# A change to a kernel

A Trainium2 kernel in raw Bass. Each change is traced through the code before it is run; then its result is given, and at the end why.

## The inputs

From the reference program:

~~~python
D_MODEL = 1024
BATCH = 1
SEQ = 1024
DEPTH = 2
GRID_W = 64
CTX_LEN = 256
NORM_EPS = 1e-6
ROPE_BASE = 10000.0
Q_BLOCK = 128
MLA_HEADS = 6
MLA_Q_RANK = 256
MLA_KV_RANK = 128
MLA_NOPE = 64
MLA_ROPE = 32
MLA_V = 64
MLA_WIDTH = MLA_HEADS * MLA_V
MLA_SCALE = (MLA_NOPE + MLA_ROPE) ** -0.5
SWA_HEADS = 6
SWA_KV_HEADS = 2
SWA_REP = SWA_HEADS // SWA_KV_HEADS
SWA_HEAD_DIM = 64
SWA_WINDOW = 128
SWA_WIDTH = SWA_HEADS * SWA_HEAD_DIM
SWA_SCALE = SWA_HEAD_DIM ** -0.5
CONV_CH = 256
CONV_K = 3
MIX_WIDTH = MLA_WIDTH + SWA_WIDTH + CONV_CH
IN_SPLITS = (MLA_Q_RANK, MLA_KV_RANK, MLA_ROPE, SWA_WIDTH, SWA_KV_HEADS * SWA_HEAD_DIM, SWA_KV_HEADS * SWA_HEAD_DIM, CONV_CH, CONV_CH, CONV_CH)
IN_WIDTH = sum(IN_SPLITS)
N_EXPERTS = 16
EXPERT_FF = 512
EC_CAPACITY_FACTOR = 2
N_MOD = 6
DEPTH_2 = 1
CHUNK = 64
PLE_DIM = 256
ROPE_THETA = 10000.0
GLA_HEADS = 4
GLA_WIDTH = D_MODEL // 2
GLA_DK = GLA_WIDTH // 2 // GLA_HEADS
GLA_DV = GLA_WIDTH // GLA_HEADS
GLA_GATE_RANK = 16
def setup_inputs(seed=0):
    out = dict(first_inputs(seed))
    for name, value in second_inputs(seed + 1).items():
        if name != "x":
            out[name + "_2"] = value
    return out
def setup_inputs(seed=0):
    import zlib
    import numpy as np
    out = dict(_drawn_inputs(seed))
    spreads = {}
    factors = {'norm1_g': 4.116,
     'mla_q_norm_g': 8.0,
     'mla_kv_norm_g': 8.0,
     'swa_sink': 8.0,
     'norm2_g': 4.761,
     'b_a_2': 2.957,
     'lam_q2_2': 8.0,
     'lam_k2_2': 8.0,
     'norm_ple_2': 3.056}
    for name, (base, spread) in spreads.items():
        noise = np.random.default_rng([zlib.crc32(name.encode()), seed]).standard_normal(out[name].shape)
        drawn = base * np.exp(spread * noise) if base else spread * noise
        out[name] = __import__('jax').numpy.asarray(drawn.astype(out[name].dtype))
    for name, factor in factors.items():
        out[name] = (out[name] * factor).astype(out[name].dtype)
    return out
~~~

## The kernel

This version passes the check below. Parts that the changes do not touch are left out, as marked.

~~~python
from contextlib import ExitStack, contextmanager
import math
import numpy as np
import concourse.bass as bass
from concourse import mybir
F32 = mybir.dt.float32
F32R = mybir.dt.float32r
BF16 = mybir.dt.bfloat16
U32 = mybir.dt.uint32
I32 = mybir.dt.int32
ALU = mybir.AluOpType
ACT = mybir.ActivationFunctionType
AX = mybir.AxisListType
P = 128
D = 1024
KD = D // P
NCTX, NLAT = 256, 1024
NT = NCTX + NLAT
TT = NT // P
CT = NCTX // P
# ... lines 21 to 23 left out
CAP_L, CAP_C = 2 * NLAT // NE, 2 * NCTX // NE
# ... lines 25 to 36 left out
ARENA = 50000
SEL0 = ARENA - 160
# ... lines 39 to 44 left out
        self.eng, self.sem, self.n, self.base = eng, sem, 0, 0
# ... lines 46 to 49 left out
class Kernel:
    def __init__(self, nc, ctx, aps, columns):
        self.nc, self.a, self.v = nc, aps, columns
        dram = lambda name, *shape: nc.dram_tensor(name, shape, F32, kind="Internal").ap()
        self.parked = dram("parked", P, KD, NT)
# ... lines 55 to 58 left out
        self.psum = ctx.enter_context(nc.psum_tensor("psum", [P, 8 * 512], F32))
        self.bank = [self.psum[:, 512 * b:512 * (b + 1)] for b in range(8)]
        self.pools = [[ctx.enter_context(nc.semaphore(f"stage{k}_{i}")) for i in range(48)] for k in range(2)]
        self.swdge = [[ctx.enter_context(nc.semaphore(f"rows{l}_{i}")) for i in range(11)] for l in range(LAYERS)]
# ... lines 63 to 66 left out
        self.ones = const("ones", [P, P])
# ... lines 68 to 79 left out
    def at(self, off, *shape, dt=F32):
        n = math.prod(shape)
        assert off + n <= ARENA, (off, shape)
        for r0, r1 in ((XT0, HT0), (HT0, PR0), (PR0, ARENA)):
            if dt == F32 and r0 <= off and off + n <= r1:
                start, size = r0, r1 - r0
                break
        else:
            head = off % 8
            start, size = off - head, head + n
        key = (start, size, dt)
        if dt != F32 or key not in self.tensors:
            name = f"words{start}_{len(self.tensors)}"
            self.tensors[key if dt == F32 else name] = t = self.nc.alloc_sbuf_tensor_at(
                name, [P, size], dt, offset=self.arena_at + 4 * start)
        else:
            t = self.tensors[key]
        v = t[:, off - start:off - start + n]
        if len(shape) == 2:
            v = v.rearrange("p (a b) -> p a b", a=shape[0])
        if len(shape) == 3:
            v = v.rearrange("p (a b c) -> p a b c", a=shape[0], b=shape[1])
        return v
    def part(self, off, *shape):
        return self.at(off, *shape, dt=F32R)
    def keep_busy(self, pe, n, bank=7):
        for _ in range(n):
# ... lines 107 to 109 left out
    def stage(self):
        nc = self.nc
        mine, before = self.pools[self.turn % 2], self.pools[(self.turn + 1) % 2]
        left = list(mine)
# ... lines 114 to 125 left out
def linear(k, M, KT, chunks, w_tile, rhs, evac, engines, wide=P, wring=FREE0, before=None, more=None):
    C = len(chunks)
    ring = k.at(wring, 2, KT * wide)
    with k.stage() as (block, sem):
        loaded, full, free = sem(2), sem(2 * C), sem(2 * C)
        own = {"act": sem(), "dve": sem()}
# ... lines 132 to 189 left out
def pick(T, m, t0, n, rows=slice(0, P)):
# ... lines 191 to 197 left out
class Modulation:
    GROUPS, G = 12, 4
    def __init__(self, k, l, sem, ring, rows, banks, columns, groups, slots=4):
# ... lines 201 to 203 left out
        self.loaded, self.made, self.taken, self.turned, self.own = sem(slots), sem(), sem(), sem(), sem()
# ... lines 205 to 209 left out
    def multiply_one(self, pe, x):
        k, j = self.k, x % self.slots
        pe.wait_ge(self.loaded[j], 16 * (x // self.slots) + 16)
        for kt in range(KD):
            part = slice(32 * (kt % 4), 32 * (kt % 4) + 32)
# ... lines 215 to 235 left out
        at = l * 6 * KD
# ... lines 237 to 247 left out
        self.m, self.first, self.n = m, first, len(m.range)
# ... lines 249 to 316 left out
class Norm:
    def __init__(self, k, sem, src, dst, KT, chunks, gain, shift, at_, width=D, each=False, parts=None,
                 parked=None, banks=range(8)):
        self.k, self.src, self.dst, self.gain, self.shift, self.width = k, src, dst, gain, shift, width
        self.parts, self.parked, self.banks = parts, parked, banks
# ... lines 322 to 327 left out
        self.squared, self.summed, self.own, self.biased, self.rooted, self.scaled = [sem() for _ in range(6)]
        self.hi_set, self.even_set, self.odd_set, self.shifted = [sem() for _ in range(4)]
# ... lines 330 to 351 left out
        for c, (t0, n, kts) in enumerate(work):
# ... lines 353 to 358 left out
        for c, (t0, n, kts) in enumerate(self.work if self.parts else []):
# ... lines 360 to 381 left out
        for c, (t0, n, kts) in enumerate(self.work):
# ... lines 383 to 398 left out
    def begin(self, pe):
# ... lines 400 to 404 left out
class Parts:
    def __init__(self, k, sem, src, KT, chunks, parts):
        self.src, self.KT, self.chunks, self.parts = src, KT, chunks, parts
        self.hi_set, self.even_set, self.odd_set = sem(), sem(), sem()
    def rest(self, eng, c, kt):
        t0, n = self.chunks[c]
# ... lines 411 to 416 left out
        for c, (t0, n) in enumerate(self.chunks):
# ... lines 418 to 420 left out
        for c, (t0, n) in enumerate(self.chunks):
# ... lines 422 to 425 left out
        for c, (t0, n) in enumerate(self.chunks):
            for kt in range(0, self.KT, 2):
                self.rest(dve, c, kt)
    def begin(self, pe):
        pass
def norm(k, src, dst, KT, chunks, gain, shift, at_=FREE0, width=D, each=False):
# ... lines 432 to 438 left out
    def __init__(self, k, sem, src, chunks, gain, parts, ring, r, banks, first=None, width=D, slots=8, place=lambda c, kt: KD * c + kt + 1):
# ... lines 440 to 442 left out
        self.first = first
        self.sums_of, self.linked = 2 if first else 1, None
        self.hi_set, self.lo_set, self.squared, self.paired, self.summed, self.meaned, self.rooted, self.r_set, self.own = [sem() for _ in range(9)]
    def his(self, act, c, kts):
        t0, n = self.chunks[c]
# ... lines 448 to 450 left out
        t0, n = self.chunks[c]
# ... lines 452 to 456 left out
        t0, n = self.chunks[c]
# ... lines 458 to 465 left out
        for c, (t0, n) in enumerate(self.chunks):
# ... lines 467 to 471 left out
        t0, n = self.chunks[c]
# ... lines 473 to 481 left out
        t0, n = self.chunks[c]
        dve.wait_ge(self.summed, KD // 2 * self.sums_of * (c + 1))
        bank = lambda w: self.k.bank[self.banks[self.sums_of * c + w]][:, 0:n]
# ... lines 485 to 497 left out
        t0, n = self.chunks[c]
# ... lines 499 to 503 left out
        t0, n = self.chunks[c]
# ... lines 505 to 603 left out
def split_linear(k, M, KT, chunks, w_tile, x, evac, engines, wring, make=None, before=None, beside=None, whi=None, wide=P):
    C, W = len(chunks), KT * wide
    raw, lo = k.at(wring, 2, W), k.part(wring, 2, W)
    hi = k.part(wring + 2 * W if whi is None else whi, 2, W)
    with k.stage() as (block, sem):
        loaded, full, free = sem(2), sem(2 * C), sem(2 * C)
        w_hi, w_lo, pre = sem(), sem(), sem()
        own = {"act": sem(), "dve": sem()}
# ... lines 612 to 681 left out
CKV, KR, SK, SVT, CQ, SQ, CB, CC, CU = 0, 1, 2, 3, 4, 6, 9, 11, 13
SV0 = FREE0
TAB0 = SV0 + 2 * NT
def prepare(k, l, with_ctx):
    PR = k.at(PR0, 15, NT)
    MIX = k.at(HT0, KD, NT)
    SV = k.at(SV0, NT // P * 2, P)
# ... lines 689 to 695 left out
    with k.stage() as (block, sem):
        ld, swapped, used, tfull, own, z, y = [sem() for _ in range(7)]
# ... lines 698 to 730 left out
        def _(dve):
# ... lines 732 to 746 left out
            for f in range(2):
                dve.wait_ge(z, 2)
                for n, (t0, ln) in enumerate(seq):
# ... lines 750 to 753 left out
                    ins = dve.scalar_tensor_tensor(yy[:, t0:t0 + ln - 1], zz[:, t0 + 1:t0 + ln], taps(2, f),
# ... lines 755 to 757 left out
def window_attention(k, l, with_ctx):
    PR, MIX, SV = k.at(PR0, 15, NT), k.at(HT0, KD, NT), k.at(SV0, NT // P * 2, P)
    sink = k.negsink[:, 6 * l:6 * l + 6]
    prev, nxt, idb = (k.bmask[:, n * P:(n + 1) * P] for n in range(3))
    NB, H, WIDE = NLAT // P, 6, 72
    o = XT0
    keys, klo = k.part(o, 2, NT), k.part(o + 2 * NT, 2, NT)
# ... lines 765 to 771 left out
    pt = k.at(TAB0 + 1280, 2, 5, P)
    mx, nb, es = k.at(o, 64), k.at(o + 64, 64), k.at(o + 128, 2, 8)
    assert o + 144 <= HT0
    blocks = ([(0, c) for c in range(CT)] if with_ctx else []) + [(1, b) for b in range(NB)]
    units = [(kind, b, h) for kind, b in blocks for h in range(H)]
    N = len(units)
# ... lines 778 to 781 left out
    half = lambda g: slice(64 * g, 64 * g + 64)
    sums = lambda n: k.bank[6 + n % 2][:, 0:H * WIDE].rearrange("p (h c) -> p h c", c=WIDE)
    with k.stage() as (block, sem):
        k_hi, k_lo, q_hi, q_lo, s_full, nb_set, p_set, sk_set, own = [sem() for _ in range(9)]
        t_full, pt_a, pt_b, pv_done, args_set, o_out, blank, backed, placed = [sem() for _ in range(9)]
# ... lines 787 to 862 left out
        def _(act):
            def keys_of(n):
                t0, nt = pieces[n]
                for g in range(2):
                    for r in (g, 1 - g):
                        ins = act.activation(keys[half(r), g, t0:t0 + nt], PR[half(g), SK, t0:t0 + nt], ACT.Copy)
                    ins.then_inc(k_hi, 1)
            def queries(n):
# ... lines 871 to 873 left out
                for g in range(2):
                    act.activation(qs[g][half(g), n % 2, :, :], PR[half(g), SQ:SQ + 3, t0:t0 + P], ACT.Copy).then_inc(q_hi, 1)
            def exps(u):
# ... lines 877 to 880 left out
                act.activation(pr[:, u % 2, 0:n], k.psum[:, 1024 * (u % 2):1024 * (u % 2) + n], ACT.Exp,
                               bias=nb[:, u:u + 1], scale=SWA_SCALE).then_inc(p_set, 1)
# ... lines 883 to 891 left out
            for u in range(N):
                if u + 1 < N:
# ... lines 894 to 898 left out
                act.activation(pt[:, u % 2, 0:n, :], k.bank[4][:, 0:n * P].rearrange("p (a b) -> p a b", b=P), ACT.Copy).then_inc(pt_a, 1)
# ... lines 900 to 904 left out
        def _(dve):
            link = Links(dve, own)
            def keys_of(n):
                t0, nt = pieces[n]
                for g in range(2):
                    dve.wait_ge(k_hi, 2 * n + g + 1)
                    dve.tensor_tensor(klo[half(g), g, t0:t0 + nt], PR[half(g), SK, t0:t0 + nt], keys[half(g), g, t0:t0 + nt].bitcast(F32),
                                      ALU.subtract).then_inc(k_lo, 1)
            def queries(n):
                t0 = tokens(*blocks[n])
                for g in range(2):
                    dve.wait_ge(q_hi, 2 * n + g + 1)
                    dve.tensor_tensor(qs[g][half(1 - g), n % 2, :, :], PR[half(g), SQ:SQ + 3, t0:t0 + P],
                                      qs[g][half(g), n % 2, :, :].bitcast(F32), ALU.subtract).then_inc(q_lo, 1)
            def maxima(u):
                h = units[u][2]
                dve.wait_ge(s_full, u + 1)
                n = tiles(u) * P
                link(dve.reduce_max(mx[:, u:u + 1], k.psum[:, 1024 * (u % 2):1024 * (u % 2) + n], AX.X))
                dve.tensor_scalar(nb[:, u:u + 1], mx[:, u:u + 1], -SWA_SCALE, sink[:, h:h + 1], ALU.mult, ALU.min).then_inc(nb_set, 1)
            def arguments(n):
                dve.wait_ge(nb_set, H * (n + 1))
                dve.tensor_tensor(es[:, n % 2, 0:H], nb[:, H * n:H * (n + 1)], sink, ALU.subtract).then_inc(args_set, 1)
            def outputs(n):
                e = es[:, n % 2, 0:H]
                per_head = e.rearrange("p (h a) -> p h a", a=1)
                dve.wait_ge(sk_set, n + 1)
                dve.wait_ge(pv_done, H * (n + 1))
                if n >= 2:
                    dve.wait_ge(backed, n - 1)
                link(dve.tensor_tensor(per_head, sums(n)[:, :, 64:65], per_head, ALU.add))
                link(dve.reciprocal(e, e))
                dve.tensor_tensor(heads[:, n % 2], sums(n)[:, :, 0:64], per_head.to_broadcast([P, H, 64]), ALU.mult).then_inc(o_out, 1)
            def place(n):
                t0 = tokens(*blocks[n])
                dve.wait_ge(backed, n + 1)
                dve.tensor_copy(MIX[:, 3:6, t0:t0 + P], k.bank[6 + n % 2][:, 0:3 * P].rearrange("p (f c) -> p f c", c=P)).then_inc(placed, 1)
# ... lines 942 to 948 left out
            for u in range(N):
                if tiles(u) > 4:
# ... lines 951 to 953 left out
                    dve.tensor_copy(pt[:, u % 2, 4, :], k.bank[5][:, 0:P]).then_inc(pt_b, 1)
                if u + 2 < N:
# ... lines 956 to 958 left out
                if u > H:
                    if u % H == 1:
                        outputs(u // H - 1)
# ... lines 962 to 965 left out
            outputs(N // H - 1)
            place(N // H - 1)
KT0, V0 = PR0 + 6 * NT, PR0 + 12 * NT
MLA_ROW = 96
def latent_projections(k, l, with_ctx):
    PR = k.at(PR0, 15, NT)
    QT, KT, V = k.at(XT0, 6, NT), k.at(KT0, 6, NT), k.at(V0, NT // P * 6, P)
# ... lines 973 to 981 left out
    upto = lambda eng, x: sum(takes(eng, y) for y in range(x + 1))
    with k.stage() as (block, sem):
# ... lines 984 to 1008 left out
        def values(eng, t, bank):
            return copy(eng, V[:, 6 * t:6 * t + 6, 0:64], bank[:, 0:384].rearrange("p (a b) -> p a b", b=64))
        @block.scalar
        def _(act):
            for x, (kind, m, t0, n) in enumerate(items):
                if not takes("act", x):
                    continue
                bank = k.bank[x % 8]
                act.wait_ge(full, x + 1)
                if kind == "k":
                    ins = act.activation(KT[0:64, 2 * m, t0:t0 + n], bank[0:64, 0:n], ACT.Copy)
                elif kind == "q":
                    r = slice(0, 64 if x in rotated else 96)
                    ins = act.activation(QT[r, m, t0:t0 + n], bank[r, 0:n], ACT.Copy)
                    if t0 == latents[0][0]:
                        act.activation(KT[64:96, m, :], PR[64:96, KR, :], ACT.Copy)
                else:
                    ins = values(act, m, bank)
                ins.then_inc(out["act"], 1)
            act.wait_ge(ready, len(rotated))
        @block.vector
        def _(dve):
            for x, (kind, m, t0, n) in enumerate(items):
                if not takes("dve", x):
                    continue
                bank = k.bank[x % 8]
                dve.wait_ge(full, x + 1)
                if kind == "k":
                    dve.tensor_copy(KT[0:64, 2 * m + 1, t0:t0 + n], bank[64:P, 0:n]).then_inc(out["dve"], 1)
                elif kind == "q":
                    y, s = rotated.index(x), slice(t0 - NCTX, t0 - NCTX + n)
                    if y == 0:
                        dve.wait_ge(tab_in, 16)
                    dve.tensor_tensor(QT[64:96, m, t0:t0 + n], bank[64:96, 0:n], table[64:96, s], ALU.mult).then_inc(turned, 1)
                    if y >= 3:
                        dve.wait_ge(ready, y - 2)
                    dve.tensor_tensor(tmp[64:96, y % 3, :], bank[96:P, 0:n], table[96:P, s], ALU.mult).then_inc(out["dve"], 1)
                else:
                    values(dve, m, bank).then_inc(out["dve"], 1)
        @block.gpsimd
        def _(pool):
            pool.memset(V[:, :, 64:P], 1.0).then_inc(ones_set, 1)
            pool.wait_ge(ones_set, 1)
            for y, x in enumerate(rotated):
                kind, m, t0, n = items[x]
                pool.wait_ge(turned, y + 1)
                pool.wait_ge(out["dve"], upto("dve", x))
# ... lines 1056 to 1070 stand in the diff
        units += [(h, NCTX + 512 * g, 512, NT // P) for g in range(2)]
    N = len(units)
    steps = [(u, t) for u in range(N) for t in range(units[u][3])]
    begin = [steps.index((u, 0)) for u in range(N)] + [len(steps)]
    def parts_of(u):
        h, t0, n, keys = units[u]
# ... lines 1077 to 1083 stand in the diff
        return range(u + 1, min(u + 2 if u + 1 < N and units[u + 1][3] > CT else u + 3, N))
    def share(u, t):
        mine = ahead(u)
        if not mine:
            return range(0)
        lo, hi, last = upto[mine[0]], upto[mine[-1] + 1], units[u][3] - 2
        cut = lambda x: lo + min(hi - lo, -(-(hi - lo) * min(x, last) // last))
        return range(cut(t), cut(t + 1))
    ripe = lambda u: max(units[u][3] - 2, 1)
    opening = 2 if with_ctx else 1
# ... lines 1094 to 1100 stand in the diff
            def rough(p):
                u, q, c0, n = pieces[p]
# ... lines 1103 to 1111 stand in the diff
                if u:
                    pe.wait_ge(m_row, u)
                n = units[u][2]
                pe.matmul(k.bank[M_BANK][:, 0:n], k.ones[:, :].bitcast(F32R), flat(spread[:, u % 2, 0:n // P, :]),
                          start=True, stop=True).then_inc(m_full, 1)
            def exact(x):
                u, t = steps[x]
                h, t0, n, keys = units[u]
                if t == 0:
                    pe.wait_ge(m_row, u + 1)
                    pe.wait_ge(lo_set, 2 * h + 2)
                if x >= 2:
                    pe.wait_ge(p_set, x - 1)
                to, key = k.bank[C_BANK[x % 2]][:, 0:n], slice(t * P, (t + 1) * P)
# ... lines 1126 to 1154 stand in the diff
                if h >= 2:
                    act.wait_ge(c_full, begin[first_of[h - 1]])
                first = 0 if with_ctx else NCTX
                act.activation(k_hi[0:96, h % 2, :], KT[0:96, h, :], ACT.Copy).then_inc(hi_set, 1)
                act.activation(q_hi[0:96, h % 2, first:NT], QT[0:96, h, first:NT], ACT.Copy).then_inc(hi_set, 1)
            def shift_row(u):
# ... lines 1161 to 1177 stand in the diff
                if t == ripe(u) and u + 1 < N:
# ... lines 1179 to 1201 stand in the diff
                    if cuts > 1:
                        link(dve.reduce_max(mx[:, u % 3, 0:queries], pm[:, u % 3, 0:queries, 0:cuts], AX.X))
                    m = mx[:, u % 3, 0:queries]
                    link(dve.tensor_scalar(m, m if cuts > 1 else pm[:, u % 3, 0:queries, 0], -1.0, None, ALU.mult))
                    if u >= 2:
                        dve.wait_ge(m_full, u - 1)
                    each = lambda v: v.to_broadcast([P, queries, P])
                    dve.tensor_tensor(spread[:, u % 2, 0:queries, :], each(k.ident.rearrange("p (a c) -> p a c", a=1)),
                                      each(m.rearrange("p (q a) -> p q a", a=1)), ALU.mult).then_inc(m_set, 1)
# ... lines 1211 to 1242 stand in the diff
        sp.dma_start(XT, k.a["x"] if l == 0 else k.parked).then_inc(pre, 16)
    chunks = ALL if with_ctx else LAT
    parts = token_parts(k, PR0, HT0)
    rest = lambda sem: BesideTiles(Modulation(k, 0, sem, PR0 + KD * NT, FREE0 + 6 * D, (6,), 7, range(6, 12), slots=2), 1)
    residual(k, KD, KD, chunks, lambda m: tile_of(k.a["w_o"][l], m), parts, lambda m, t0: mod(k, l, 2, m, t0), parked,
             make=lambda sem: Parts(k, sem, MIX, KD, chunks, parts), beside=rest if l == 0 else None)
def mod(k, l, part, m, t0):
    s = 1 if t0 < NCTX else 0
    col = l * 6 * KD + part * KD + m
    return k.mods[:, col, s:s + 1] if isinstance(col, int) else flat(k.mods[:, sl(col), s:s + 1])
def residual(k, M, KT, chunks, w_tile, rhs, gate, before=None, wring=FREE0, make=None, put=None, beside=None):
    XT = k.at(XT0, KD, NT)
    def evac(eng, m, t0, n, bank, link, free, pre):
        if before and isinstance(m, int) and m == 0:
            eng.wait_ge(pre, 16)
        x = pick(XT, m, t0, n)
        g = gate(m, t0) if gate else None
        if g is None:
            eng.tensor_tensor(put(m, t0, n) if put else x, bank[:, 0:n], x, ALU.add).then_inc(free, 1)
        else:
            eng.scalar_tensor_tensor(x, bank[:, 0:n], g, x, ALU.mult, ALU.add).then_inc(free, 1)
    split_linear(k, M, KT, chunks, w_tile, rhs, evac, ["dve"] * len(chunks), wring, make=make, before=before, beside=beside)
def token_parts(k, hi, lo, stride=NT, t1=0):
    h, l = k.part(hi, KD, stride), k.part(lo, KD, NT)
    return (lambda kt, t0, n: h[:, kt, t0 - t1:t0 - t1 + n]), (lambda kt, t0, n: l[:, kt, t0:t0 + n])
def norm_and_park(k, parts, XT, chunks, gain, shift, at_, banks):
    made = {}
    def make(sem):
        made["parked"] = sem()
        made["norm"] = Norm(k, sem, XT, XT, KD, chunks, gain, shift, at_, parts=parts, parked=made["parked"], banks=banks)
        return made["norm"]
    def park(sp, pre):
        t0 = chunks[0][0]
# ... lines 1276 to 1278 left out
def project_in(k, l, with_ctx):
    X, PR, MIX = k.at(XN0, KD, NT), k.at(PR0, 15, NT), k.at(HT0, KD, NT)
    xhi, xlo = k.part(HT0, KD, NT + 2), k.part(XT0, KD, NT + 2)
    col = lambda t: t if t < NCTX else t + 2
    parts = [lambda kt, t0, n, x=x: x[:, kt, col(t0):col(t0) + n] for x in (xhi, xlo)]
    SV = k.at(SV0, NT // P * 2, P)
    o = SV0 + 2 * NT
    r = k.at(o, NT)
    raw, wlo, whi = k.at(o + NT, 2, D), k.part(o + NT, 2, D), k.part(o + NT + 2 * D, 2, D)
    tmp, zeros, bias = k.at(o + NT + 4 * D, NLAT), k.at(SEL0 - D, D), k.at(o + NT + 4 * D + NLAT, 15, 2)
    assert o + NT + 4 * D + NLAT + 30 <= SEL0 - D
# ... lines 1290 to 1301 left out
    first = 0 if with_ctx else NCTX
    q_parts = [(0, NCTX), (NCTX, 512), (NCTX + 512, 512)] if with_ctx else [(NCTX, 512), (NCTX + 512, 512)]
    at = {m: n for n, m in enumerate(order)}
    KV_SUMS, TURN, Q_SUMS = 3, 5, 6
    last = 3 * ((M - 1) % 2) + 2
    acc = k.moe[l] if with_ctx else k.moe[l][NCTX:NT, :]
    shifts = k.mods[:, l * 6 * KD:l * 6 * KD + KD, :]
    with k.stage() as (block, sem):
        loaded, full, free, w_hi, w_lo = sem(2), sem(6), sem(6), sem(), sem()
        ready, shifted, tables_in, parked = sem(), sem(), sem(), sem()
# ... lines 1312 to 1315 left out
        S = Scaled(k, sem, lambda kt, t0, n: X[:, kt, t0:t0 + n], ALL, gain, parts, PR0, r, (6, 7, 6), slots=16,
                   place=lambda c, kt: 2 * kt + c + 1 if c < 2 else 2 * KD + kt + 1)
        @block.sync
        def _(sp):
            for n in range(M):
# ... lines 1321 to 1323 left out
                if n == 1 and l:
                    sp.dma_start(k.parked, X).then_inc(parked, 16)
                if n == 2:
                    sp.wait_ge(S.lo_set, 3 * KD)
# ... lines 1328 to 1330 left out
                    for to, name in ((table, "kr_table"), (cos, "swa_cos"), (sin, "swa_sin")):
                        sp.dma_start(to, k.a[name]).then_inc(tables_in, 16)
        @block.tensor
        def _(pe):
            k.keep_busy(pe, 22)
            def sums(n):
                if n in (KV_SUMS, KV_SUMS + 1):
                    pe.wait_ge(kv_sq, 1)
                    if n == KV_SUMS:
                        for c in (1, 2):
                            t0, nt = ALL[c]
                            pe.matmul(k.bank[5 + c][:, 0:nt], k.ones[:, :], square[:, t0:t0 + nt], start=True, stop=True).then_inc(kv_sum, 1)
                    else:
                        pe.wait_ge(kv_mean, 2)
                        pe.matmul(k.bank[6][:, 0:NCTX], k.ones[:, :], square[:, 0:NCTX], start=True, stop=True).then_inc(kv_sum, 1)
# ... lines 1346 to 1355 left out
                if n in (Q_SUMS, Q_SUMS + 1):
                    pe.wait_ge(q_sq, 2)
                    for c, (t0, nt) in enumerate(q_parts):
                        if (c < 2) != (n == Q_SUMS):
                            continue
# ... lines 1361 to 1364 left out
                        for f, q in enumerate((square, square2)):
                            mm = pe.matmul(k.bank[6 + c % 2][:, 0:nt], k.ones[:, :], q[:, t0:t0 + nt], start=(f == 0), stop=(f == 1))
                        mm.then_inc(q_sum, 1)
            for n in range(M):
# ... lines 1369 to 1372 left out
                for c, (c0, nc) in enumerate(cols[n]):
# ... lines 1374 to 1376 left out
                    for kt in range(KD):
                        if n == 0 and c == 0:
                            pe.wait_ge(S.lo_set, 2 * kt + 2)
                        if n == 0 and c == 1:
                            pe.wait_ge(S.lo_set, 2 * KD + kt + 1)
                        w, out = slice(kt * P, (kt + 1) * P), k.bank[b][:, 0:nc]
                        pe.matmul(out, whi[:, j, w], xhi[:, kt, c0:c0 + nc], start=(kt == 0), stop=False)
                        pe.matmul(out, whi[:, j, w], xlo[:, kt, c0:c0 + nc], start=False, stop=False)
                        mm = pe.matmul(out, wlo[:, j, w], xhi[:, kt, c0:c0 + nc], start=False, stop=(kt == KD - 1))
# ... lines 1386 to 1391 left out
        def _(pool):
# ... lines 1393 to 1395 left out
            t = acc.shape[0] // P
            pool.dma_start(acc.rearrange("(t p) n -> p t n", p=P),
# ... lines 1398 to 1406 left out
            pool.tensor_tensor(MIX[:, 6, first:NT], PR[:, CU, first:NT], PR[:, CB, first:NT], ALU.mult).then_inc(z, 1)
            pool.wait_ge(zeroed, 16)
        @block.scalar
        def _(act):
            def split(n):
# ... lines 1412 to 1414 left out
                act.activation(whi[:, n % 2, :], raw[:, n % 2, :], ACT.Copy).then_inc(w_hi, 1)
# ... lines 1416 to 1422 left out
            def extra(n):
# ... lines 1424 to 1431 left out
                if n == TURN:
                    for g in range(3):
                        act.wait_ge(turned, g + 1)
                        nt = min(4, NT // P - 4 * g)
                        act.activation(SV[:, 8 * g:8 * g + 2 * nt, 0:64], k.bank[6 + g % 2][:, 0:nt * P].rearrange("p (a b) -> p a b", b=64), ACT.Copy).then_inc(own_sv, 1)
# ... lines 1437 to 1464 left out
        def _(dve):
# ... lines 1466 to 1469 left out
            def take(n):
# ... lines 1471 to 1473 left out
                for c, (c0, nc) in enumerate(cols[n]):
# ... lines 1475 to 1485 left out
                    ins = dve.tensor_tensor(PR[:, m, t0:t0 + nc - skip], bank[:, skip:nc], r[:, t0:t0 + nc - skip], ALU.mult)
# ... lines 1487 to 1496 left out
            def turn(m):
                dve.wait_ge(ready, at[m] + 1)
                x = PR[:, m, NCTX:NT]
                for g in range(4):
                    a, b = slice(32 * g, 32 * g + 32), slice(32 * (g ^ 1), 32 * (g ^ 1) + 32)
                    ins = dve.tensor_tensor(tmp[a, :], PR[b, m, NCTX:NT], sin[b, :], ALU.mult)
# ... lines 1503 to 1505 left out
            def convolve(f):
                dve.wait_ge(z, f + 1)
                zz, yy = PR[:, CC + f, :], PR[:, CU + f, :]
                for t0, nt in ([(0, NCTX)] if with_ctx else []) + [(NCTX, NLAT)]:
# ... lines 1510 to 1512 left out
                    ins = dve.scalar_tensor_tensor(yy[:, t0:t0 + nt - 1], zz[:, t0 + 1:t0 + nt], taps(2, f),
# ... lines 1514 to 1582 left out
    with_ctx = l < LAYERS - 1
# ... lines 1584 to 1592 left out
def route(k, l, with_ctx):
    X, Y = k.at(XT0, KD, NT), k.at(HT0, KD, NT)
# ... lines 1595 to 1616 left out
    ROW = (7, 0, 1)
    with k.stage() as (block, sem):
        ld, flip_in, sq_set, wp_set, shb_set, sh_full, sh_out, summed, part_set, folded = [sem() for _ in range(10)]
        meaned, rooted, r_set, y_set, row_full, row_out, added, fold_set = [sem() for _ in range(8)]
        sent = sem(3)
        sub, ex, aff, afft, top, back, own, late, turned = [sem() for _ in range(9)]
# ... lines 1623 to 1626 left out
        def _(sp):
# ... lines 1628 to 1631 left out
            if not with_ctx:
                for j in range(2):
                    if j:
                        sp.wait_ge(row_full, 2 * n)
                    to, w_gu, w_d = k.at(HT0, 2, 12 * 1024)[:, 1 - j, :], k.swdge[l][7 + j], k.swdge[l][9 + j]
# ... lines 1637 to 1640 left out
        def _(pe):
            k.keep_busy(pe, 6)
            def raw(c):
                which, t0, nt = chunks[c]
                for kt in range(KD):
                    part = slice(32 * (kt % 4), 32 * (kt % 4) + 32)
# ... lines 1647 to 1660 left out
            def squares(c, kt, place):
                t0, nt = chunks[c][1:]
                part = slice(32 * place, 32 * place + 32)
                return pe.matmul(k.bank[c][part, 0:nt], counter, Y[:, kt, t0:t0 + nt], start=False, stop=(kt >= 4), skip_group_check=True)
            def fold_part(c):
                which, t0, nt = chunks[c]
                pe.wait_ge(part_set, c + 1)
                for x in range(nt // P):
                    t = t0 // P + x
                    mm = pe.matmul(k.bank[SUM][:, 32 * t:32 * t + 32], parts[:, c, x * P:(x + 1) * P], fold, start=True, stop=True,
                                   skip_group_check=True)
                return mm
            def affinities():
                pe.wait_ge(aff, 1)
                for t in tiles:
                    rr = ctx_rows if t < CT else half_rows[(t - CT) // 4]
                    c0 = (t if t < CT else (t - CT) % 4) * P
# ... lines 1678 to 1864 left out
def experts(k, l, with_ctx):
    ring = k.at(HT0, 2, 12 * 1024)
    o = HT0 + 24 * 1024
    W = SLOTS if with_ctx else CAP_L
# ... lines 1869 to 1881 left out
    acc = k.moe[l]
# ... lines 1883 to 1898 left out
    with k.stage() as (block, sem):
# ... lines 1900 to 1973 left out
        def _(pe):
            k.keep_busy(pe, 70 if with_ctx else 16)
            def transposes(e, i, j, steady):
# ... lines 1977 to 1979 left out
                for g, (k0, kn) in enumerate(groups):
# ... lines 1981 to 1985 left out
                    for kt in range(k0, k0 + kn):
                        c0 = (kt - k0) * W
# ... lines 1988 to 1990 left out
                for g, (k0, kn) in enumerate(groups if with_ctx else []):
                    for kt in range(k0, k0 + kn):
                        c0 = (kt - k0) * W
# ... lines 1994 to 1997 left out
            def body(i, first, last):
                for j in range(2):
# ... lines 2000 to 2018 left out
                    def down(bank, c0, c1, half):
                        for kt in range(4):
                            w0 = 8192 + kt * D + half * 512
                            if thirds:
                                w, to = slice(kt * D + half * 512, kt * D + half * 512 + 512), k.bank[bank][0:CAP_L, :]
# ... lines 2024 to 2126 left out
def combine(k, l, with_ctx):
    XT = k.at(XT0, KD, NT)
    XM, XN = k.at(XM0, KD, NLAT), k.at(XN0, KD, NT)
    R = 8
# ... lines 2131 to 2133 left out
    with k.stage() as (block, sem):
# ... lines 2135 to 2142 left out
        def _(pe):
            k.keep_busy(pe, 9)
            for i in range(len(tiles)):
                pe.wait_ge(loaded[i % R], 16 * (i // R) + 16)
                for q in range(2):
# ... lines 2148 to 2150 left out
                    for f in range(4):
                        c0 = (4 * q + f) * P
# ... lines 2153 to 2155 left out
        def _(dve):
            for i, t in enumerate(tiles):
                tok = t * P
                for q in range(2):
                    n = 2 * i + q
                    dve.wait_ge(full, n + 1)
                    for f in range(4):
                        m = 4 * q + f
                        to = XN[:, m, tok:tok + P] if with_ctx else XM[:, m, tok - NCTX:tok - NCTX + P]
                        ins = dve.scalar_tensor_tensor(to, k.bank[n % 8][:, f * P:(f + 1) * P], mod(k, l, 5, m, tok), XT[:, m, tok:tok + P],
                                                       ALU.mult, ALU.add)
                    ins.then_inc(free, 1)
def second_half(k, l, gain):
    with_ctx = l < LAYERS - 1
    XT, HT = k.at(XT0, KD, NT), k.at(HT0, KD, NT)
# ... lines 2171 to 2174 left out
NCH = NLAT // GC
LT = NLAT // P
DH, DSCALE = 4, 64 ** -0.5
LAM_INIT = 0.8 - 0.6 * math.exp(0.0)
FFT = 22
GQ, GK, GA, GG, DQ, DK, GV, DV = 0, 2, 4, 5, 9, 13, 17, 21
NPROJ = 25
# ... lines 2182 to 2192 left out
def project2(k):
    X, PR = k.at(XM0, KD, NLAT), k.at(PR0, NPROJ, NLAT)
# ... lines 2195 to 2197 left out
    pos, t1, sn, cs = (PR[:, GG + n, :] for n in range(4))
# ... lines 2199 to 2226 left out
        ins = dve.tensor_tensor(PR[:, order[n], 512 * c:512 * c + 512], bank[:, :], r2[:, 512 * c:512 * c + 512], ALU.mult)
# ... lines 2228 to 2323 left out
def linear_attention(k):
    PR, MIX = k.at(PR0, NPROJ, NLAT), k.at(HT0, KD, NT)
    b = decay_sums(k)
    kd, V, qb = k.at(XT0, 2, NLAT), k.at(XT0 + 2048, LT, 512), k.at(XT0 + 6144, 2, NLAT)
# ... lines 2328 to 2339 left out
        ld, vt, vt_a, kt_full, kt_d, s_ready, af, aset, ofull, oout, dsf, own, zer, grown = [sem() for _ in range(14)]
# ... lines 2341 to 2566 left out
def differential_attention(k):
    PR, MIX = k.at(PR0, NPROJ, NLAT), k.at(HT0, KD, NT)
    V, pr = k.at(XT0, LT, 512), k.at(XT0 + 4096, 3, 2, NLAT)
# ... lines 2570 to 2575 left out
    units = [(h, i) for h in range(DH) for i in range(LT)]
    N = len(units)
# ... lines 2578 to 2587 left out
        ld, vt, vt_a, s_full, nbs, ps, own, w2, tfull, t_a, t_d, of, oo = [sem() for _ in range(13)]
# ... lines 2589 to 2801 left out
def feed_up(k):
    X, H = k.at(XF0, KD, NLAT), k.at(PR0, FFT, NLAT)
    o = PR0 + FFT * NLAT
    U, Y = k.at(o, 2, NLAT + 2), k.at(o + 2 * (NLAT + 2), 2, NLAT)
# ... lines 2806 to 2844 left out
    X = k.at(XT0, KD, NT)
# ... lines 2846 to 2851 left out
    total = k.at(o + 4 * D, NLAT)
# ... lines 2853 to 2856 left out
        p_full, gated, sig, mixed_in, added, squared, gathered, t_full, t_mean, t_root, t_inv, scaled = [sem() for _ in range(12)]
# ... lines 2858 to 2863 left out
        early = k.at(o + 4 * D + NLAT, 8)
# ... lines 2865 to 3020 left out
def feed_down(k, load_residual):
    XT, H = k.at(XT0, KD, NT), k.at(PR0, FFT, NLAT)
# ... lines 3023 to 3091 left out
def second_block(k):
    XT, HT, PR, MIX = k.at(XT0, KD, NT), k.at(HT0, KD, NT), k.at(PR0, NPROJ, NLAT), k.at(HT0, KD, NT)
# ... lines 3094 to 3174 left out
    off, at = {}, 0
# ... lines 3176 to 3235 left out
~~~

## The check

Each version is built for the chip and then run in the instruction-level simulator with its race detector on. The run must end, and the outputs must be finite and agree with the reference within bounds. A version can fail by a data race, a semaphore race, a deadlock, NaN or inf, wrong values, a read of memory that it has not written, or a refusal by the build. The simulator fills memory that was never written with NaN and refuses most reads of bytes that still belong to an earlier tile.

## Change 1, to the kernel above

~~~diff
--- before.py
+++ after.py
@@ -1056,15 +1056,15 @@
                 pool.tensor_tensor(QT[64:96, m, t0:t0 + n], QT[64:96, m, t0:t0 + n], tmp[64:96, y % 3, :], ALU.add).then_inc(ready, 1)
 def latent_attention(k, l, with_ctx):
     QT, KT, V, MIX = k.at(XT0, 6, NT), k.at(KT0, 6, NT), k.at(V0, NT // P * 6, P), k.at(HT0, KD, NT)
-    H, R, LAG, ROW = 6, 4, 2, MLA_ROW
+    H, R, LAG, ROW, BATCH = 6, 7, 1, MLA_ROW, 4
     k_hi, k_lo, q_hi = k.part(PR0, 2, NT), k.part(PR0 + 2 * NT, 2, NT), k.part(PR0 + 4 * NT, 2, NT)
     q_lo = k.part(XT0 + 6 * NT, 2, NT)
     o = V0 + 6 * NT
-    pt, rec = k.at(o, R, 512), k.at(o + R * 512, 512)
-    pm, mx = k.at(o + (R + 1) * 512, 3, 4, 4), k.at(o + (R + 1) * 512 + 48, 3, 4)
-    one = k.at(o + (R + 1) * 512 + 64, NT)
-    spread = k.part(o + (R + 1) * 512 + 64 + NT, 2, 4, P)
-    assert o + (R + 1) * 512 + 64 + NT + 8 * P <= SEL0
+    pt, rec, acc = k.at(o, R, 512), k.at(o + R * 512, 512), k.at(o + (R + 1) * 512, 2, 512)
+    o += (R + 3) * 512
+    pm, mx = k.at(o, 3, 4, 4), k.at(o + 48, 3, 4)
+    spread = k.part(o + 64, 2, 4, P)
+    assert o + 64 + 8 * P <= SEL0
     units = []
     for h in range(H):
         units += [(h, 0, NCTX, CT)] if with_ctx else []
@@ -1077,7 +1077,16 @@
         return [(q, c0, min(512, keys * P - c0)) for q in range(n // P) for c0 in range(0, keys * P, 512)]
     pieces = [(u,) + p for u in range(N) for p in parts_of(u)]
     upto = [sum(len(parts_of(v)) for v in range(u)) for u in range(N + 1)]
-    S_BANK, C_BANK, O_BANK, M_BANK = (0, 1, 2), (3, 4), (5, 6), 7
+    S_BANK, D_BANK, C_BANK, O_BANK, M_BANK = (0, 1), 2, (3, 4), (5, 6), 7
+    batches = [(u, t, min(t + BATCH, units[u][3])) for u in range(N) for t in range(0, units[u][3], BATCH)]
+    batch_of = {begin[u] + t: i for i, (u, t0, t1) in enumerate(batches) for t in range(t0, t1)}
+    issued = {begin[u] + t1 - 1 + LAG: i for i, (u, t0, t1) in enumerate(batches)}
+    sums_in = [sum(units[v][3] - 1 for v in range(u)) for u in range(N + 1)]
+    added = lambda x: sums_in[steps[x][0]] + max(steps[x][1], 1)
+    whole = {begin[u + 1] + 2: u for u in range(N)}
+    lower = {begin[u + 1] + 3: u for u in range(N)}
+    out_at = {begin[u + 1] + 4 + half: (u, half) for u in range(N) for half in range(2)}
+    END = len(steps) + 6
     def ahead(u):
         if units[u][3] <= CT:
             return range(u + 1, u + 1)
@@ -1094,7 +1103,7 @@
     first_of = [min(u for u in range(N) if units[u][0] == h) for h in range(H)]
     with k.stage() as (block, sem):
         hi_set, lo_act, lo_set, one_set, a_full, a_max, m_set, m_full, m_row = [sem() for _ in range(9)]
-        c_full, p_set, d_done, rec_set, o_out, own = [sem() for _ in range(6)]
+        c_full, p_set, d_done, rec_set, o_out, own, summed, den_full, low_set, joined = [sem() for _ in range(10)]
         @block.tensor
         def _(pe):
             k.keep_busy(pe, 5)
@@ -1103,9 +1112,9 @@
                 h, t0 = units[u][:2]
                 if p == upto[first_of[h]]:
                     pe.wait_ge(hi_set, 2 * h + 2)
-                if p >= 3:
-                    pe.wait_ge(a_max, p - 2)
-                pe.matmul(k.bank[S_BANK[p % 3]][:, 0:n], q_hi[0:96, h % 2, t0 + q * P:t0 + (q + 1) * P], k_hi[0:96, h % 2, c0:c0 + n],
+                if p >= 2:
+                    pe.wait_ge(a_max, p - 1)
+                pe.matmul(k.bank[S_BANK[p % 2]][:, 0:n], q_hi[0:96, h % 2, t0 + q * P:t0 + (q + 1) * P], k_hi[0:96, h % 2, c0:c0 + n],
                           start=True, stop=True).then_inc(a_full, 1)
             def shift_rows(u):
                 pe.wait_ge(m_set, u + 1)
@@ -1126,29 +1135,39 @@
                 pe.matmul(to, k_hi[0:ROW + 1, h % 2, key], q_hi[0:ROW + 1, h % 2, t0:t0 + n], start=True, stop=False)
                 pe.matmul(to, k_hi[0:96, h % 2, key], q_lo[0:96, h % 2, t0:t0 + n], start=False, stop=False)
                 pe.matmul(to, k_lo[0:96, h % 2, key], q_hi[0:96, h % 2, t0:t0 + n], start=False, stop=True).then_inc(c_full, 1)
-            def values(x):
-                u, t = steps[x]
+            def values(i):
+                u, first, end = batches[i]
                 h, t0, n, keys = units[u]
-                if t == 0 and u >= 2:
+                if first == 0 and u >= 2:
                     pe.wait_ge(o_out, 2 * (u - 1))
-                pe.wait_ge(p_set, x + 1)
-                pe.matmul(k.bank[O_BANK[u % 2]][:, 0:n], V[:, 6 * t + h, :], pt[:, x % R, 0:n],
-                          start=(t == 0), stop=(t == keys - 1)).then_inc(d_done, 1)
+                pe.wait_ge(p_set, begin[u] + end)
+                for t in range(first, end):
+                    mm = pe.matmul(k.bank[O_BANK[u % 2]][64 * (t % 2):64 * (t % 2) + 64, 0:n], V[:, 6 * t + h, 0:64],
+                                   pt[:, (begin[u] + t) % R, 0:n], start=(t < 2), stop=(t >= keys - 2), skip_group_check=True)
+                mm.then_inc(d_done, 1)
+            def denominators(u):
+                n = units[u][2]
+                pe.wait_ge(summed, sums_in[u + 1])
+                if u:
+                    pe.wait_ge(rec_set, 2 * u)
+                pe.matmul(k.bank[D_BANK][:, 0:n], k.ones[:, :], acc[:, u % 2, 0:n], start=True, stop=True).then_inc(den_full, 1)
             for p in range(upto[opening]):
                 rough(p)
-            pe.wait_ge(one_set, 1)
+            pe.wait_ge(one_set, 2)
             shift_rows(0)
-            for x in range(len(steps)):
-                u, t = steps[x]
-                exact(x)
-                for p in share(u, t):
-                    rough(p)
-                if t == ripe(u) and u + 1 < N:
-                    shift_rows(u + 1)
-                if x >= LAG:
-                    values(x - LAG)
-            for x in range(len(steps) - LAG, len(steps)):
-                values(x)
+            for x in range(END):
+                if x < len(steps):
+                    u, t = steps[x]
+                    exact(x)
+                if x in whole:
+                    denominators(whole[x])
+                if x < len(steps):
+                    for p in share(u, t):
+                        rough(p)
+                    if t == ripe(u) and u + 1 < N:
+                        shift_rows(u + 1)
+                if x in issued:
+                    values(issued[x])
         @block.scalar
         def _(act):
             def operands(h):
@@ -1161,17 +1180,24 @@
                 h, t0, n, keys = units[u]
                 act.wait_ge(m_full, u + 1)
                 act.activation(q_hi[ROW:ROW + 1, h % 2, t0:t0 + n], k.bank[M_BANK][ROW:ROW + 1, 0:n], ACT.Copy).then_inc(m_row, 1)
+            def lower_half(u):
+                n = units[u][2]
+                act.wait_ge(den_full, u + 1)
+                act.wait_ge(d_done, batch_of[begin[u + 1] - 1] + 1)
+                act.activation(acc[64:P, u % 2, 0:n], k.bank[O_BANK[u % 2]][0:64, 0:n], ACT.Copy).then_inc(low_set, 1)
             operands(0)
-            for b in range(2):
-                act.wait_ge(one_set, 1)
-                ins = act.activation(k_hi[ROW:ROW + 1, b, :], one[ROW:ROW + 1, :], ACT.Copy)
             shift_row(0)
-            for x in range(len(steps)):
+            for x in range(END):
+                if x in lower:
+                    lower_half(lower[x])
+                if x >= len(steps):
+                    continue
                 u, t = steps[x]
                 h, t0, n, keys = units[u]
                 act.wait_ge(c_full, x + 1)
                 if x >= R:
-                    act.wait_ge(d_done, x - R + 1)
+                    act.wait_ge(d_done, batch_of[x - R] + 1)
+                    act.wait_ge(summed, added(x - R))
                 act.activation(pt[:, x % R, 0:n], k.bank[C_BANK[x % 2]][:, 0:n], ACT.Exp, scale=MLA_SCALE).then_inc(p_set, 1)
                 if x == begin[first_of[h]] and h + 1 < H:
                     operands(h + 1)
@@ -1179,23 +1205,26 @@
                     shift_row(u + 1)
         @block.gpsimd
         def _(pool):
-            pool.memset(one[ROW:ROW + 1, :], 1.0).then_inc(one_set, 1)
-            pool.wait_ge(one_set, 1)
-            for h in range(1, H):
-                first = 0 if with_ctx else NCTX
-                pool.wait_ge(hi_set, 2 * h + 2)
-                if h >= 2:
-                    pool.wait_ge(c_full, begin[first_of[h - 1]])
-                pool.tensor_tensor(k_lo[0:96, h % 2, :], KT[0:96, h, :], k_hi[0:96, h % 2, :].bitcast(F32), ALU.subtract).then_inc(lo_set, 1)
-                pool.tensor_tensor(q_lo[0:96, h % 2, first:NT], QT[0:96, h, first:NT], q_hi[0:96, h % 2, first:NT].bitcast(F32),
-                                   ALU.subtract).then_inc(lo_set, 1)
+            for b in range(2):
+                pool.memset(k_hi[ROW:ROW + 1, b, :].bitcast(F32), 1.0).then_inc(one_set, 1)
+            for x, (u, t) in enumerate(steps):
+                if t == 0:
+                    continue
+                n = units[u][2]
+                pool.wait_ge(p_set, x + 1)
+                if t == 1 and u >= 2:
+                    pool.wait_ge(o_out, 2 * (u - 1))
+                if t > 1:
+                    pool.wait_ge(summed, sums_in[u] + t - 1)
+                total = pt[:, (x - 1) % R, 0:n] if t == 1 else acc[:, u % 2, 0:n]
+                pool.tensor_tensor(acc[:, u % 2, 0:n], total, pt[:, x % R, 0:n], ALU.add).then_inc(summed, 1)
         @block.vector
         def _(dve):
             link = Links(dve, own)
             def maximum(p):
                 u, q, c0, n = pieces[p]
                 dve.wait_ge(a_full, p + 1)
-                dve.reduce_max(pm[:, u % 3, q, c0 // 512:c0 // 512 + 1], k.bank[S_BANK[p % 3]][:, 0:n], AX.X).then_inc(a_max, 1)
+                dve.reduce_max(pm[:, u % 3, q, c0 // 512:c0 // 512 + 1], k.bank[S_BANK[p % 2]][:, 0:n], AX.X).then_inc(a_max, 1)
                 if p + 1 == upto[u + 1]:
                     queries, cuts = units[u][2] // P, -(-units[u][3] * P // 512)
                     dve.wait_ge(a_max, p + 1)
@@ -1211,32 +1240,38 @@
             def outputs(u, half):
                 h, t0, n, keys = units[u]
                 c = slice(half * n // 2, (half + 1) * n // 2)
-                bank = k.bank[O_BANK[u % 2]]
-                dve.wait_ge(d_done, begin[u + 1])
-                dve.reciprocal(rec[0:64, c], bank[64:P, c]).then_inc(rec_set, 1)
+                mine = slice(64 * (h % 2), 64 * (h % 2) + 64)
+                to = MIX[mine, h // 2, t0 + c.start:t0 + c.stop]
+                dve.wait_ge(den_full, u + 1)
+                dve.reciprocal(rec[:, c], k.bank[D_BANK][:, c]).then_inc(rec_set, 1)
+                dve.wait_ge(low_set, u + 1)
+                dve.tensor_tensor(to, k.bank[O_BANK[u % 2]][64:P, c], acc[64:P, u % 2, c], ALU.add).then_inc(joined, 1)
+                dve.wait_ge(joined, 2 * u + half + 1)
                 dve.wait_ge(rec_set, 2 * u + half + 1)
-                dve.tensor_tensor(MIX[64 * (h % 2):64 * (h % 2) + 64, h // 2, t0 + c.start:t0 + c.stop], bank[0:64, c], rec[0:64, c],
-                                  ALU.mult).then_inc(o_out, 1)
+                dve.tensor_tensor(to, to, rec[mine, c], ALU.mult).then_inc(o_out, 1)
             first = 0 if with_ctx else NCTX
-            dve.wait_ge(hi_set, 1)
-            dve.tensor_tensor(k_lo[0:96, 0, :], KT[0:96, 0, :], k_hi[0:96, 0, :].bitcast(F32), ALU.subtract).then_inc(lo_set, 1)
-            dve.wait_ge(hi_set, 2)
-            dve.tensor_tensor(q_lo[0:96, 0, first:NT], QT[0:96, 0, first:NT], q_hi[0:96, 0, first:NT].bitcast(F32),
-                              ALU.subtract).then_inc(lo_set, 1)
+            def rests(h, part):
+                dve.wait_ge(hi_set, 2 * h + 1 + part)
+                if h >= 2:
+                    dve.wait_ge(c_full, begin[first_of[h - 1]])
+                if part == 0:
+                    dve.tensor_tensor(k_lo[0:96, h % 2, :], KT[0:96, h, :], k_hi[0:96, h % 2, :].bitcast(F32), ALU.subtract).then_inc(lo_set, 1)
+                else:
+                    dve.tensor_tensor(q_lo[0:96, h % 2, first:NT], QT[0:96, h, first:NT], q_hi[0:96, h % 2, first:NT].bitcast(F32),
+                                      ALU.subtract).then_inc(lo_set, 1)
+            rest_at = {begin[first_of[h - 1]] + 7 + 2 * part: (h, part) for h in range(1, H) for part in range(2)}
+            rests(0, 0)
+            rests(0, 1)
             for p in range(upto[opening]):
                 maximum(p)
-            for u in range(N):
-                left = [0, 1] if u else []
-                mine = [p for t in range(units[u][3]) for p in share(u, t)]
-                early = len(share(u, 0)) + len(share(u, 1))
-                for y, p in enumerate(mine):
-                    if left and y >= early and (y - early) % 2 == 0:
-                        outputs(u - 1, left.pop(0))
-                    maximum(p)
-                for half in left:
-                    outputs(u - 1, half)
-            for half in range(2):
-                outputs(N - 1, half)
+            for x in range(END):
+                if x in out_at:
+                    outputs(*out_at[x])
+                if x in rest_at:
+                    rests(*rest_at[x])
+                if x < len(steps):
+                    for p in share(*steps[x]):
+                        maximum(p)
 def mixed(k, l, with_ctx):
     XT, MIX = k.at(XT0, KD, NT), k.at(HT0, KD, NT)
     def parked(sp, pre):
~~~

### Trace

1. The diff, hunk by hunk.
 - Hunk 1: R goes 4 to 7 and LAG 2 to 1. BATCH=4 and `acc` (2 x 512) are new, `one` goes, and `pm`, `mx` and `spread` move.
 - Hunk 2: rough scores keep banks 0 and 1, and bank 2 becomes `D_BANK`. Tables `batches`, `batch_of`, `issued`, `sums_in`, `added`, `whole`, `lower`, `out_at` and `END` are new.
 - Hunk 3: semaphores `summed`, `den_full`, `low_set`, `joined`.
 - Hunk 4: `rough` waits `a_max` at p-1 and uses bank p%2.
 - Hunk 5: `values` runs per batch, even t to partitions 0-63 and odd t to 64-127. `denominators` is new, and the PE loop is rewritten.
 - Hunk 6: ACT gains `lower_half`, loses the copies of the ones row, and its `pt` guard becomes two waits.
 - Hunk 7: Pool memsets the ones row of `k_hi` and sums `pt` into `acc`. Its subtractions leave for DVE.
 - Hunk 8: DVE `outputs`, `rests` and the order of its loop.

2. Space. V0 = PR0 + 12 NT and o = V0 + 6 NT, so o = PR0 + 23040 words. The tail was 5·512+64+1280+1024 = 4928 words and is now 10·512+64+1024 = 6208, growth 1280 words = 5120 bytes. The value of PR0 is in a left-out line. If two 10240-word regions precede it, the end is 20480+23040+6208 = 49728 against SEL0 = 49840, which fits by 448 bytes. Nothing printed contradicts that.

3. Numbers for the layer with context. A unit has 2 key tiles (context) or 10 (latent): u0 ctx, u1, u2 latent, u3 ctx, u4, u5 latent, and so on. So begin = 0, 2, 12, 22, 24, 34, 44. `with_ctx = l < LAYERS - 1`, and `if n == 1 and l` shows that a second layer exists, so the first layer has context.

4. Are the two halves of the O bank legal? `start=(t < 2)` sets `first_mm` once in quadrants 0-1 (t=0) and once in quadrants 2-3 (t=1). The Trainium skill's PSUM page says the bits are cleared per bank and written quadrants, so t=1 does not clear t=0's sums. `stop=(t >= keys - 2)` covers the last of each half for 2 and 10. This closes.

5. Is a `pt` slot reused too early? Exp(x) writes slot x%7 after `batch_of[x - R] + 1` and `added(x - R)`. Tile t=0 is read by the t=1 add, hence max(t,1), and tile t≥1 by add number t. x=7: slot 0 was step 0, unit 0, batch 0, sum 1. x=9: slot 2 was step 2, unit 1 t=0, batch 1, sums_in[1]+1 = 2. Both readers are covered. Those values were issued no later than PE step x-7+3+1 = x-3, so that wait alone cannot stall. Closed.

6. `acc` reuse: the t=1 add at u≥2 waits `o_out` 2(u-1), which is both halves of unit u-2. Those follow `low_set`, which follows `den_full`, so the PE read, ACT write and DVE read of that slot all come earlier. `acc[64:P]` is rewritten by ACT only after `den_full`. Closed.

7. Ones row: the two memsets write row 96 of `k_hi`, while `operands` writes rows 0:96, which are disjoint. PE waits `one_set` 2 before any `exact`. Closed for ordering. The float32r view written through a bitcast is a small build uncertainty; the Trainium skill does not say.

8. DVE operands: the add reads PSUM 64:128 and SBUF 64:128, so one PSUM input. The multiply reads `to` and `rec[mine]`, both starting at the same partition, so the held and hang rules on start quadrants do not bite. `joined` and `rec_set` are waited at 2u+half+1 before the same-engine reads. Closed.

9. D bank reuse. `denominators(u)` does `if u: pe.wait_ge(rec_set, 2 * u)`, which needs both reciprocals of every unit up to u-1. It runs at PE step `begin[u + 1] + 2`. The second reciprocal of unit u-1 is in `outputs(u-1, 1)`, at DVE step begin[u]+5. Does the PE reach its wait before DVE can get there?
 - u=1: PE step 14 needs rec_set 2, from outputs(0,·) at DVE steps 6 and 7. Fine.
 - u=2: PE step 24 needs 4, from outputs(1,·) at DVE 16 and 17. Fine.
 - u=3 (context): PE step begin[4]+2 = 26 needs 6. outputs(2,0) is at DVE step begin[3]+4 = 26 and outputs(2,1) at 27. The wait sits one step ahead of its setter.

10. Does DVE need anything from PE between its steps 26 and 27? At step 26 DVE does `outputs(2,0)` and then `for p in share(*steps[x]): maximum(p)`. Step 26 is (u=4, t=2). `ahead(4)`: unit 5 has 10 > CT, so range(5, 6). `parts_of(5)` has 4 query blocks x 3 cuts = 12 pieces. `last` = 8, cut(2) = lo+3, cut(3) = lo+ceil(4.5) = lo+5. So `share(4, 2)` is pieces lo+3 and lo+4, not empty.

11. The PE order at x=26 is `exact(26)`, then `if x in whole: denominators(whole[x])`, then `for p in share(u, t): rough(p)`. PE therefore stops at rec_set ≥ 6 with pieces lo+3 and lo+4 not issued. DVE does `outputs(2,0)`, raising rec_set to 5, then `maximum(lo+3)` does `dve.wait_ge(a_full, p + 1)`, which only that unissued rough can meet. The sixth `rec_set` increment is behind it on the same in-order queue. The cycle is closed: PE waits for DVE, and DVE waits for PE.

12. Can another engine break it? `rec_set` is incremented only in `outputs`, and `a_full` only in `rough`. ACT and Pool touch neither. The opening pieces cover units 0 and 1 only, so unit 5's were not issued beforehand. All the lines of the PE and DVE loops are printed, and the order is independent of timing.

13. Do the steps up to there run? denominators(2) at 24 waits summed through unit 2, and Pool's t=1 add there needs o_out 2 from outputs(0,·) at DVE 6 and 7. `values` for unit 2's first batch needs the same o_out 2. `lower_half(2)` on ACT at step 25 needs den_full 3 from PE step 24. None is blocked, so step 26 is reached.

14. Weighing: the wait at PE step 26 of the context layer cannot be met on any schedule, because it needs a DVE step behind maxima whose scores PE issues after the wait. No race or bad value found comes earlier. A build refusal over space or the float32r view remains a small alternative. The forecast is a deadlock.

Verdict before the run: it deadlocks (chance of passing: 4 in 100).

### Result

The version deadlocked.

~~~text
DeadlockException: Deadlock detected!
simulate(): machine quiescent with 36 timeline(s) still parked — deadlock:
  core 0 I-4916: parked on SemWait { wait: SyncWait { sync_type: semaphore, id: 112, ant_name: Some("stage0_12"), wait_mode: sem_ge_imm, wait_value: Some(6), wait_reg: None }, receive_overhead_ns: 29 }
  core 0 I-5953: parked on SemWait { wait: SyncWait { sync_type: semaphore, id: 116, ant_name: Some("stage0_16"), wait_mode: sem_ge_imm, wait_value: Some(4), wait_reg: None }, receive_overhead_ns: 4 }
  core 0 I-6516: parked on SemWait { wait: SyncWait { sync_type: semaphore, id: 113, ant_name: Some("stage0_13"), wait_mode: sem_ge_imm, wait_value: Some(6), wait_reg: None }, receive_overhead_ns: 35 }
  core 0 I-6957: parked on SemWait { wait: SyncWait { sync_type: semaphore, id: 104, ant_name: S
~~~

## Trying a fix

Steps 9 to 11 hold: likely `stage0_12` at 6 is PE's `rec_set` wait in `denominators(3)`, and 16 at 4 and 13 at 6 are `den_full` and `o_out`; the message is cut there. Issuing step 26's roughs before that wait supplies DVE's missing `a_full`.

~~~diff
--- before.py
+++ after.py
@@ -1160,6 +1160,4 @@
                     u, t = steps[x]
                     exact(x)
-                if x in whole:
-                    denominators(whole[x])
                 if x < len(steps):
                     for p in share(u, t):
@@ -1167,4 +1165,6 @@
                     if t == ripe(u) and u + 1 < N:
                         shift_rows(u + 1)
+                if x in whole:
+                    denominators(whole[x])
                 if x in issued:
                     values(issued[x])
~~~

At step 26 PE now issues both roughs first, so DVE passes its maxima and reaches `outputs(2, 1)`, the sixth `rec_set`. That output needs only `den_full` 3 and `low_set` 3, both from earlier steps. ACT's `lower_half(3)` at 27 and Pool's `o_out` 6 then follow, and the pattern repeats per head. No count or space changes. The remaining risk is a race or a numerical fault that the deadlock hid. Chance of passing: 86 in 100.

The patched version passed the check.

The run confirms that issuing the step's roughs first removes the cycle, in the simulator alone, as the patched version was not run on a chip. The patch cures the fault and gives up only PE's placing of the denominator matmul ahead of up to two roughs. The tables `whole` and `out_at` are another place to mend. The try's matching of semaphore names to waits guesses at left-out lines.

## Why change 1 failed

The code decides it: a wait's setter must not lie behind work that the waiter holds back. Before the change PE had no `rec_set` wait; its `o_out` wait reached two units back, and DVE finished unit 2's outputs in context unit 3, which has no maxima. A chip would hang too (not run): the Trainium skill's page on debugging hangs lists unsatisfiable waits as a cause.

The trace in hindsight. Steps 9 to 11 decided it. Recounted, begin 22 and 24, cuts 3 and 5, and 12 pieces all agree.

Step 8 is false in "the held and hang rules on start quadrants do not bite". For even h the add's SBUF input `acc[64:P, ...]` starts in quadrant 2 and the multiply's first input `to` starts at partition 0, so the multiply is held. That only delays it; both its SBUF inputs share a quadrant, so the hang rule does not apply.

Step 2's space total rested on the left-out value of `PR0`, and its "Nothing printed contradicts that" is false: `project_in` holds `xlo` at `XT0` and `xhi` at `HT0` at the same time, each `KD * (NT + 2)` = 10256 words, so a 10240-word region would make them overlap. The runs settle that doubt and step 7's float32r view: the build accepted both, and the patched version passed with them unchanged.

To carry over. When per-unit work is rescheduled at fixed offsets from the unit's end and units differ in length, compare each wait's step with its setter's step for a short unit following a long one, and look for work the waiter still owes the setter's in-order queue.
